# A change to a kernel

A Trainium2 kernel in raw Bass. Each change is traced through the code before it is run; then its result is given, and at the end why.

## The inputs

From the reference program:

~~~python
D_MODEL = 1024
BATCH = 1
SEQ = 128
DEPTH = 2
DEC_BATCH = 1
DEC_SEQ = 512
PAST_LEN = 128
GRID_W = 64
MIX_WIDTH = D_MODEL
CONV_CH = D_MODEL // 4
HYENA_CH = D_MODEL // 4
FOURIER_CH = D_MODEL // 4
HEAD_DIM = 64
N_Q_HEADS = (D_MODEL // 4) // HEAD_DIM
N_KV_HEADS = N_Q_HEADS // 2
Q_PER_KV = N_Q_HEADS // N_KV_HEADS
ATT_CH = N_Q_HEADS * HEAD_DIM
IN_COLS = 2 * CONV_CH + 3 * HYENA_CH + FOURIER_CH + (N_Q_HEADS + 2 * N_KV_HEADS) * HEAD_DIM
CONV_WIDTH = 31
SHORT_WIDTH = 3
HYENA_ORDER = 2
HYENA_EMB = 33
HYENA_FFN = 64
HYENA_DECAY_TARGET = 1e-2
HYENA_FAST_PCT = 0.3
HYENA_SLOW_PCT = 1.5
HYENA_SHIFT = 0.05
WINDOW = 128
ATT_BLOCK = 128
ROPE_BASE = 10000.0
N_GROUPS = 4
EXPERTS_PER_GROUP = 8
N_EXPERTS = N_GROUPS * EXPERTS_PER_GROUP
TOP_K = 2
D_EXPERT = 256
MOE_BLOCK = 256
N_MOD = 6
EPS = 1e-6
NEG_INF = -1e30
kernel_name = "hybrid_prefix_diffusion_trunk_step"
~~~

The reference program's inputs, by name, type and shape:

~~~text
x_prompt: float32 [1, 128, 1024]
x_sample: float32 [1, 512, 1024]
cache_k: float32 [1, 2, 128, 2, 64]
cache_v: float32 [1, 2, 128, 2, 64]
c: float32 [1, 1024]
c_ctx: float32 [1024]
ada_w: float32 [2, 1024, 6144]
ada_b: float32 [2, 6144]
norm1_g: float32 [2, 1024]
norm2_g: float32 [2, 1024]
w_in: float32 [2, 1024, 2048]
conv_dw_w: float32 [2, 31, 256]
conv_dw_b: float32 [2, 256]
conv_ln_g: float32 [2, 256]
conv_ln_b: float32 [2, 256]
hy_short_w: float32 [2, 3, 768]
hy_short_b: float32 [2, 768]
hy_fw1: float32 [2, 33, 64]
hy_fb1: float32 [2, 64]
hy_freq1: float32 [2, 64]
hy_fw2: float32 [2, 64, 64]
hy_fb2: float32 [2, 64]
hy_freq2: float32 [2, 64]
hy_fw3: float32 [2, 64, 1024]
hy_fb3: float32 [2, 1024]
hy_d: float32 [2, 2, 256]
attn_sink: float32 [2, 4]
w_out: float32 [2, 1024, 1024]
router_coarse_w: float32 [2, 1024, 4]
router_coarse_b: float32 [2, 4]
router_fine_w: float32 [2, 1024, 32]
router_fine_b: float32 [2, 32]
exp_gate: float32 [2, 32, 1024, 256]
exp_up: float32 [2, 32, 1024, 256]
exp_down: float32 [2, 32, 256, 1024]
norm_f_g: float32 [1024]
~~~

## The kernel

This version passes the check below. Parts that the changes do not touch are left out, as marked.

~~~python
import numpy as np
import concourse.bass as bass
from concourse import mybir
from contextlib import ExitStack
F32 = mybir.dt.float32
I32 = mybir.dt.int32
U32 = mybir.dt.uint32
ALU = mybir.AluOpType
ACT = mybir.ActivationFunctionType
AX = mybir.AxisListType
P = 128
D = 1024
# ... lines 13 to 15 left out
NT = T // P
DEPTH = 2
# ... lines 18 to 24 left out
NG, EPG, NE, FE = 4, 8, 32, 256
TOPK = 2
SLOTS = 2
# ... lines 28 to 30 left out
BR = 64
HALF = D // 2
NTHR = -(-T // BR)
NOVER = (T * TOPK - 1) // BR
NBLK = -(-(NE + NOVER) // SLOTS) * SLOTS
NSTAT = NE - 2 * SLOTS
# ... lines 37 to 89 left out
def trunk(nc, io, out):
    ctx = ExitStack()
    with ctx:
        def sem(name):
            return ctx.enter_context(nc.semaphore(name))
        def sb(name, shape, dt=F32):
            return ctx.enter_context(nc.sbuf_tensor(name, shape, dt))
        def at(base, off, *dims):
            n = int(np.prod(dims))
            v = base[:, off:off + n]
            if len(dims) == 1:
                return v
            names = "abcde"[:len(dims)]
            return v.rearrange("p (" + " ".join(names) + ") -> p " + " ".join(names),
                               **{x: d for x, d in zip(names[1:], dims[1:])})
        X = sb("X", [P, NT, D])
# ... lines 106 to 146 left out
        wgt_ = sb("wgt", [P, 2, NT])
        wgt = [wgt_[:, q, :] for q in range(2)]
        work = sb("work", [P, 8192])
        hflat = hT[:, :, :].rearrange("p k t -> p (k t)")
        yflat = yT[:, :, :].rearrange("p k t -> p (k t)")
# ... lines 152 to 179 left out
        feo = at(yflat, 0, 2, 2, 2, CH)
        fA = at(yflat, 2560, 2, 2, T)
        fm = at(yflat, 0, 2, T)
# ... lines 183 to 189 left out
        evod = [at(b, 2560, NT, 2, CH) for b in (yflat, hflat)]
        knew = at(yflat, 0, 2, NT, CH)
# ... lines 192 to 195 left out
        adarow = at(work, 7168, HALF)
        nbrow = [at(work, 5760 + l * P, P)[0:8 * KC, :] for l in range(DEPTH)]
        xn = [at(work, 2048, D), at(work, 6144, D)]
# ... lines 199 to 205 stand in the diff
        sg = at(work, 6144, SLOTS, FE)
        hid = at(work, 6656, SLOTS, FE)
        he = at(work, 7168, SLOTS, 2, BR)
        ycomb = [at(work, 2 * D * t, TOPK, D) for t in range(NT - 1)] + [at(yflat, 0, TOPK, D)]
        nfb = at(hflat, 2 * UNIT, D)
# ... lines 211 to 215 left out
        def rt(*dims):
            o = R[0]
            R[0] += int(np.prod(dims))
            return at(yflat, o, *dims)
        ohs = at(work, 6144, 2 * NT, P)
        lg = at(work, 7680, NT, 36)
        ebt = at(work, 2 * D, NE, NE)
# ... lines 223 to 232 left out
        gexp = kept(NT, NG)
# ... lines 234 to 238 left out
        both = kept(NT + 1, NE)
        before = kept(NT + 1, NE)
        assert R[0] <= 1120, R
        R[0] = 0
        gsum = rt(NT)
        ediff = rt(NT)
        emx = rt(NT)
        eden = rt(NT)
        ohr = rt(2 * NT, NE)
        over = rt(NE)
        cum = rt(NE)
        exc = rt(NE)
        thr = rt(NTHR)
        selr = rt(2, NT)
        sele = rt(2, NT)
        flo = rt(2, NT)
# ... lines 255 to 260 stand in the diff
        assert R[0] <= 3072, R
        ebi = sb("ebi", [P, NBLK], I32)
# ... lines 263 to 268 stand in the diff
        G_dram = nc.dram_tensor("g_scratch", (DEPTH, 2, 2, 2, HALF), F32, kind="Internal").ap()
        H_dram = nc.dram_tensor("h_scratch", (T, D), F32, kind="Internal").ap()
        K_dram = nc.dram_tensor("k_scratch", (2 * DEPTH, P, 2 * NT * CH), F32, kind="Internal").ap()
        Y_dram = nc.dram_tensor("y_scratch", (T * TOPK, D), F32, kind="Internal").ap()
# ... lines 273 to 290 left out
        dchain = sem("dchain")
# ... lines 292 to 358 left out
        gate_out = sem("gate_out")
        gate_in = sem("gate_in")
        wo_mm = sem("wo_mm")
        x_mid = sem("x_mid")
        hs_mm = sem("hs_mm")
        hs_ev = sem("hs_ev")
# ... lines 365 to 367 left out
        ro_exp = sem("ro_exp")
# ... lines 369 to 371 left out
        ro_tab = sem("ro_tab")
        ro_1h = sem("ro_1h")
# ... lines 374 to 379 stand in the diff
        xt_mm = sem("xt_mm")
        xe_ok = sem("xe_ok")
# ... lines 382 to 386 left out
        y_mm = sem("y_mm")
        ye_ok = sem("ye_ok")
# ... lines 389 to 391 left out
        d_yout = [sem(f"d_yout{s}") for s in range(SLOTS)]
        d_ic = sem("d_ic")
        d_xt = sem("d_xt")
        d_xe = sem("d_xe")
        d_g = sem("d_g")
        d_sg = sem("d_sg")
        d_hm = sem("d_hm")
        d_ht = sem("d_ht")
        d_he = sem("d_he")
        d_y = sem("d_y")
        d_ye = sem("d_ye")
        nop = sem("nop")
        over_range = range(d_wg[0].num, nop.num + 1)
        assert len(over_range) == 19, "the semaphores of the overflow loop lie in one range"
# ... lines 406 to 412 stand in the diff
        y_fin = sem("y_fin")
        per_layer = {s.num: n for s, n in (
# ... lines 415 to 421 left out
            (at_t, 20), (at_te, 20), (at_pv, 5), (at_o, 20), (yd_ok, 5),
            (hy_lay, 3), (hy_phase, 2), (hy_sine, 2), (hy_f, 10), (hy_raw, 10), (hy_abs, 10), (hy_eo, 10), (hy_norm, 2),
# ... lines 424 to 436 stand in the diff
        def wbuf(j, *dims):
            return at(ring[:, j % 4, :], 0, *dims)
        def w_count(l, j):
            return 16 * (2 + 3 * l + j // 4) + 16 * ((j % 4 == 3) * l + (j == OUT_U + 3)) + l * 32 * uses(0, gu_units, j % 4, NSTAT)
# ... lines 441 to 453 left out
        def dn_count(l, n):
            q = dn_slot(l, n)
            earlier = 16 * l * uses(0, dn_units, q, NSTAT) if q < SLOTS else 16 * apos.count(4)
# ... lines 457 to 476 left out
        def filter_parameters(eng, l):
            for dst, src in (
# ... lines 479 to 487 left out
                eng.dma_start(dst, src).then_inc(fpar_in, 16)
        @block.sync
        def _(sp):
# ... lines 491 to 512 left out
            def out_unit(l, j):
# ... lines 514 to 517 left out
                if j == 3:
                    w = io["w_out"][l][3 * CH:4 * CH, :].rearrange("(g r d) n -> g d r n", g=2, r=2)
                    for g in range(2):
                        sp.dma_start(wbuf(OUT_U + j, 2, D)[g * HD:(g + 1) * HD], w[g]).then_inc(w_full[j % 4], 16)
                    return
                w = io["w_out"][l].rearrange("(i p) n -> p i n", p=P)
                sp.dma_start(wbuf(OUT_U + j, 2, D), w[:, 2 * j:2 * j + 2, :]).then_inc(w_full[j % 4], 16)
# ... lines 525 to 531 left out
                    sp.dma_start(qkrot[32 * b:32 * b + 32, :, :], qkraw[32 * (b ^ 1):32 * (b ^ 1) + 32, :, 0:LS]).then_inc(at_rot, 16)
            def gates_out(l):
                sp.wait_ge(mods_ok, nth(l, mods_ok, 8))
# ... lines 535 to 542 stand in the diff
            sp.dma_start(X[:, 0:4, :], io["x_sample"][0].rearrange("(t p) d -> p t d", p=P)).then_inc(x_in, 16)
            sp.dma_start(X[:, 4, :], io["x_prompt"][0]).then_inc(x_in, 16)
            for dst, name in ((win, "win"), (fwd_s, "fwd_s"), (fwd_p, "fwd_p")):
                table(dst, name, win_in)
            for p in range(8):
                ada_piece(p)
            for l in range(DEPTH):
                if l == 0:
                    in_unit(l, 0)
                    in_unit(l, 1)
                    for dst, name in ((mix_p, "mix_p"), (mix_c, "mix_c"), (mix_s, "mix_s")):
                        table(dst, name, tab_in)
# ... lines 555 to 559 left out
                if l == 0:
                    for dst, name in ((rope, "rope"), (inv_p, "inv_p"), (iota, "iota")):
                        table(dst, name, tab_in)
# ... lines 563 to 589 left out
                if l == 0:
                    for p in range(27, 33):
# ... lines 592 to 598 stand in the diff
                        ada_piece(p)
                def gate_up_in(n, e, done):
# ... lines 601 to 605 left out
                def gate_up_next(n):
                    gate_up_in(n, l * NE + n, gu_sem(l, n) if n < NSTAT else d_wg[n % SLOTS])
                def down_next(n):
                    down_in(n, l * NE + n, dn_sem(l, n) if n < NSTAT else d_wd[n % SLOTS])
# ... lines 610 to 617 left out
                sp.wait_ge(wo_mm, nth(l, wo_mm, 10))
                gate_up_next(0)
                down_next(0)
# ... lines 621 to 627 stand in the diff
                for n in range(NSTAT + SLOTS - ahead_d):
                    if n + ahead_d == NSTAT and l > 0:
                        sp.wait_ge(over_clear, l)
                    if n + ahead_g < NSTAT + SLOTS:
                        sp.wait_ge(g_mm, nth(l, g_mm, n + 1))
                        gate_up_next(n + ahead_g)
                    sp.wait_ge(y_mm, nth(l, y_mm, n + 1))
                    down_next(n + ahead_d)
                sp.wait_ge(ro_tab, l + 1)
                turns = sp.value_load(nturn[0:1, 0:1], min_val=SLOTS, max_val=(NBLK - NSTAT) // SLOTS)
                with sp.Fori(1, turns) as j:
                    for s in range(SLOTS):
                        e = sp.value_load(ebi[0:1, bass.ds(j * SLOTS + (s + NSTAT), 1)], min_val=0, max_val=NE - 1)
                        sp.wait_ge(d_g, j * SLOTS + (s - 1))
                        gate_up_in(NSTAT + s, l * NE + e, d_wg[s])
                        sp.wait_ge(d_y, j * SLOTS + (s - 1))
# ... lines 644 to 650 stand in the diff
                    sp.wait_ge(d_yout[s], turns * 16 + 16)
                yrow = Y_dram.rearrange("(t p k) d -> t p (k d)", p=P, k=TOPK)
                for t in range(NT):
                    sp.dma_start(ycomb[t].rearrange("p k d -> p (k d)"), yrow[t]).then_inc(yc_in[t], 16)
                if l + 1 < DEPTH:
                    in_unit(l + 1, 0)
                    in_unit(l + 1, 1)
                if l + 1 < DEPTH:
                    sp.wait_ge(over_done, 4 * (l + 1))
                    sp.sem_clear(over_range)
                    sp.sem_inc(over_clear)
            for t in range(NT):
                sp.wait_ge(y_fin, t + 1)
                dst = out["y_sample"][0, t * P:(t + 1) * P, :] if t < 4 else out["y_prompt"][0]
                sp.dma_start(dst, X[:, t, :]).then_inc(out_st, 16)
# ... lines 666 to 668 left out
        def _(pool):
            def parameters(l):
                for dst, src in (
# ... lines 672 to 683 left out
                    pool.dma_start(dst, src).then_inc(par_in, 16)
# ... lines 685 to 708 left out
            for l in range(DEPTH):
                for r0, name in ((0, "ada_b"), (6 * KC, "norm1_g"), (7 * KC, "norm2_g")):
                    src = io[name][l].rearrange("(r p) -> r p", p=P)
                    pool.dma_start(nbrow[l][r0:r0 + src.shape[0], :], src).then_inc(cond_in, 16)
# ... lines 713 to 729 left out
            for l in range(DEPTH):
# ... lines 731 to 762 left out
                for n in range(NSTAT):
# ... lines 764 to 769 left out
                    pool.wait_ge(ye_ok, nth(l, ye_ok, n + 1))
# ... lines 771 to 776 left out
                turns = pool.value_load(nturn[0:1, 0:1], min_val=SLOTS, max_val=(NBLK - NSTAT) // SLOTS)
                with pool.Fori(0, turns) as j:
                    for s in range(SLOTS):
                        pool.wait_ge(d_xg[s], j * 16 + 16)
                        pool.sem_inc(nop)
                        pool.wait_ge(d_yout[s], j * 16 + 16)
                        pool.sem_inc(nop)
                        pool.tensor_copy(icol[:, s, 0:1], tabs[:, 0, bass.ds(j * SLOTS + (SLOTS + s + NSTAT), 1)])
                        pool.tensor_copy(icol[:, s, 1:2], tabs[:, 1, bass.ds(j * SLOTS + (s + NSTAT), 1)]).then_inc(d_ic, 1)
                        pool.wait_ge(d_ic, j * SLOTS + (s + 1))
                        pool.sem_inc(nop)
                        pool.wait_ge(d_xt, j * SLOTS + (s + 1))
                        pool.sem_inc(nop)
                        gather_rows(s, icol[:, s, 0:1], d_xg[s])
                        pool.wait_ge(d_ye, j * SLOTS + (s + 2))
                        pool.sem_inc(nop)
                        scatter_rows(s, icol[:, s, 1:2], d_yout[s])
                for s in range(SLOTS):
                    pool.wait_ge(d_xg[s], turns * 16 + 16)
                    pool.sem_inc(nop)
                    pool.wait_ge(d_yout[s], turns * 16 + 16)
                    pool.sem_inc(nop)
                if l + 1 < DEPTH:
                    pool.dma_reset(over_range)
                    pool.sem_inc(over_done)
# ... lines 802 to 804 left out
        def _(pe):
# ... lines 806 to 883 left out
            def columns_of_x(l, n, t, banks):
# ... lines 885 to 887 left out
                for q in range(2):
                    for i in range(4):
                        k, dst = 4 * q + i, ps[:, banks[q], i * P:(i + 1) * P]
# ... lines 891 to 920 left out
            for l in range(DEPTH):
# ... lines 922 to 1143 left out
                def rows_of_h(t):
                    for q in range(2):
                        for i in range(4):
                            last = tr(ps[:, 2 + q, i * P:(i + 1) * P], hT[:, 4 * q + i, t * P:(t + 1) * P], ident)
                        last.then_inc(hs_mm, 1)
# ... lines 1149 to 1151 left out
                for t in range(NT):
                    for h in range(2):
                        n = 2 * t + h
                        if n >= 4:
                            pe.wait_ge(x_mid, nth(l, x_mid, 2 * (n - 4) + 1))
                        for k in range(KC):
                            last = mm(ps[:, (4, 6, 7, 0)[n % 4], :], yT[:, k, t * P:(t + 1) * P],
                                      wo[k // 2][:, k % 2, h * HALF:(h + 1) * HALF], start=(k == 0), stop=(k == KC - 1))
                            if k == KC - 1:
                                last.then_inc(wo_mm, 1)
# ... lines 1162 to 1171 left out
                        if h == 0 and t >= 1:
                            if t >= 2:
                                pe.wait_ge(hs_ev, nth(l, hs_ev, 2 * (t - 1)))
# ... lines 1175 to 1182 left out
                pe.wait_ge(hs_ev, nth(l, hs_ev, 2 * (NT - 1)))
                rows_of_h(NT - 1)
                pe.wait_ge(ro_oh, l + 1)
                pe.wait_ge(x_mid, nth(l, x_mid, 20))
# ... lines 1187 to 1189 left out
                pe.wait_ge(hs_ev, nth(l, hs_ev, 10))
                for n in range(2 * NT):
                    if n % NT == 0:
# ... lines 1193 to 1198 stand in the diff
                        last = tr(ps[:, 0, k * P:(k + 1) * P], xg[:, s, k * P:(k + 1) * P], ident)
                    return last
                def gate_up(s, n):
                    w = [units[i].rearrange("p (k f) -> p k f", k=KC) for i in gu_units[l][gu_slot(l, n)]]
                    for k in range(KC):
                        h, kb = k // 4, k % 4
                        for q in range(2):
                            last = mm(ps[BR * q:BR * q + BR, 1, 0:FE], xe[:, s, kb, BR * h:BR * h + BR], w[q][:, k, :],
                                      start=(k == 0), stop=(k == KC - 1))
                    return last
                def hidden_in(s):
                    for k in range(2):
                        last = tr(ps[:, 2, k * BR:(k + 1) * BR], hid[BR:P, s, k:FE:2], ident[BR:P, BR:P])
                    return last
                def down(s, n):
                    wd = units[dn_units[l][dn_slot(l, n)]].rearrange("p (k d) -> p k d", k=2)
                    for k in range(2):
                        for h in range(2):
                            last = mm(ps[BR * h:BR * h + BR, 3, :], he[:, s, k, :], wd[:, k, HALF * h:HALF * h + HALF],
# ... lines 1218 to 1221 left out
                for n in range(NSTAT):
# ... lines 1223 to 1252 left out
                    if n or l:
                        pe.wait_ge(ye_ok, nth(l, ye_ok, n))
                    down(s, n).then_inc(y_mm, 1)
                pe.wait_ge(ye_ok, nth(l, ye_ok, NSTAT))
                if l > 0:
                    pe.wait_ge(over_clear, l)
                turns = pe.value_load(nturn[0:1, 0:1], min_val=SLOTS, max_val=(NBLK - NSTAT) // SLOTS)
                pe.wait_ge(d_xg[0], 16)
                rows_in(0).then_inc(d_xt, 1)
                with pe.Fori(0, turns) as j:
                    for s in range(SLOTS):
                        i = j * SLOTS + (s + 1)
                        pe.wait_ge(d_xe, i)
                        pe.wait_ge(d_wg[s], j * 32 + 32)
                        gate_up(s, NSTAT + s).then_inc(d_g, 1)
# ... lines 1268 to 1273 left out
                        pe.sem_inc(nop)
# ... lines 1275 to 1277 left out
                        pe.wait_ge(d_ye, i)
                        down(s, NSTAT + s).then_inc(d_y, 1)
                pe.wait_ge(d_ye, turns * SLOTS + 1)
                if l + 1 < DEPTH:
                    pe.sem_inc(over_done)
# ... lines 1283 to 1291 left out
        def _(act):
            A = nc.scalar.activation
            def scaled_rows(l, n, t):
                act.wait_ge(st_dg, norm_event(l, n, t) + 1)
                rows = ycomb[t][:, 1, :] if l and n == 0 else xn[t % 2]
                A(rows, X[:, t, :], ACT.Copy, scale=stat[:, 2, n, t:t + 1]).then_inc(xn_ok, 1)
            def statistics(l, n, t, out_):
                e = norm_event(l, n, t)
                A(out_, X[:, t, :], ACT.Square, accum_out=stat[:, 0, n, t:t + 1]).then_inc(st_sq, 1)
                act.wait_ge(st_sq, e + 1)
                A(stat[:, 1, n, t:t + 1], stat[:, 0, n, t:t + 1], ACT.Sqrt, bias=epsc[:, :], scale=1.0 / D).then_inc(st_rt, 1)
            def modulate(l, n, t, bank):
# ... lines 1304 to 1306 left out
                for i in range(4):
                    last = A(hT[:, i, t * P:(t + 1) * P], ps[:, bank, i * P:(i + 1) * P], ACT.Identity,
                             scale=gain[:, l, n, i, g:g + 1], bias=mods[:, l, 2 * n, i, g:g + 1])
                last.then_inc(h_act, 1)
            def ada_rows(l, b):
                act.wait_ge(a_used, 24 * l + 8 * b + 8)
                r0, r1 = ((0, P), (64, P), (0, 64))[b]
                A(adarow[r0:r1, :], ps[r0:r1, 5, :], ACT.Copy).then_inc(row_ev, 1)
# ... lines 1315 to 1323 left out
            def filter_even(l, o, f):
# ... lines 1325 to 1328 left out
                A(ek[l][:, f, :, :], ps[:, FB, :].rearrange("p (q c) -> p q c", q=2), ACT.Copy).then_inc(hy_es, 1)
            def filter_store(l, o):
# ... lines 1331 to 1334 left out
                A(knew[:, :, 4, :], ps[:, FB, :].rearrange("p (q c) -> p q c", q=2), ACT.Copy).then_inc(hy_ke, 1)
# ... lines 1336 to 1346 left out
            def raw_rows(t):
                act.wait_ge(n_mm, 2 * t + 1)
                A(hT[:, 0:4, t * P:(t + 1) * P], ps[:, (0, 2)[t % 2], :].rearrange("p (k t) -> p k t", k=4), ACT.Copy).then_inc(h_act, 1)
# ... lines 1350 to 1378 left out
            for l in range(DEPTH):
# ... lines 1380 to 1396 left out
                for t in range(NT):
                    act.wait_ge(fo_x, nth(l, fo_x, t + 1))
                    A(fX[:, t, :], ps[:, t, 0:CH], ACT.Copy).then_inc(fo_xe, 1)
# ... lines 1400 to 1419 left out
                A(kraw[:, 0:LS], ps[:, 4, :], ACT.Copy).then_inc(at_ev, 1)
                A(kraw[:, LS:T], ps[:, 2, P:2 * P], ACT.Copy).then_inc(at_ev, 1)
                act.wait_ge(at_mm, nth(l, at_mm, 4))
                A(vtok[:, 0:4, :], ps[:, 6, :].rearrange("p (t c) -> p t c", t=4), ACT.Copy).then_inc(at_ev, 1)
                act.wait_ge(at_mm, nth(l, at_mm, 5))
                A(vtok[:, 4, :], ps[:, 7, P:2 * P], ACT.Copy)
                A(kvo[:, :, :], ps[:, 7, 0:256].rearrange("p (q c) -> p q c", q=2), ACT.Copy).then_inc(at_ev, 1)
                for c in range(2):
                    act.wait_ge(fo_b, nth(l, fo_b, c + 1))
                    A(fm[:, c, 0:LS], ps[:, 3 + c, :], ACT.Copy)
                    A(fm[:, c, LS:T], ps[:, 5 + c, 0:LP], ACT.Copy).then_inc(fo_be, 1)
# ... lines 1431 to 1437 left out
                for m in range(6):
                    last = A(u[m][:, LS:T], ps[:, (3, 6)[m // 4], m % 4 * P:(m % 4 + 1) * P], ACT.Identity,
                             scale=tap(m, 1), bias=tap(m, 3))
# ... lines 1441 to 1456 left out
                def middle_tap(m):
                    act.wait_ge(hy_u, nth(l, hy_u, m + 2))
                    A(u[m][:, 0:LS], ps[:, 7, :], ACT.Identity, scale=tap(m, 1), bias=tap(m, 3)).then_inc(hy_u1, 1)
# ... lines 1460 to 1463 left out
                for i in range(NT):
                    nk = (3, 4, 4, 3, 1)[i]
                    for h in range(4):
# ... lines 1467 to 1469 left out
                        A(probT[:, h, 0:nk * P], ps[:, 4 + h % 2, 0:nk * P], ACT.Copy).then_inc(at_te, 1)
# ... lines 1471 to 1476 left out
                for o in range(2):
                    for c in range(2):
                        act.wait_ge(hy_zt, nth(l, hy_zt, 2 * o + c + 1))
                        A(zs[:, 0:4, c * P:(c + 1) * P], ps[:, c, :].rearrange("p (t c) -> p t c", t=4), ACT.Copy)
                        A(zs[:, 4, c * P:(c + 1) * P], ps[:, 2 + c, 0:P], ACT.Copy).then_inc(hy_z, 1)
                    for f in range(2):
                        act.wait_ge(hy_fz, nth(l, hy_fz, 3 * o + 2 + f))
                        A(ez[:, f, :, :], ps[:, 2 * f, :].rearrange("p (q c) -> p q c", q=2), ACT.Copy).then_inc(hy_ez, 1)
# ... lines 1485 to 1487 left out
                def store_rows(t):
                    for q in range(2):
                        act.wait_ge(hs_mm, nth(l, hs_mm, 2 * t + q + 1))
                        if q == 0 and (l or t >= 2):
                            act.wait_ge(hs_st[t % 2], nth(l, hs_st[t % 2], 16 * (t // 2)))
                        A(htok[:, t % 2, :].rearrange("p (b k a) -> p k a b", b=KC, k=KC)[:, 4 * q:4 * q + 4, :, :],
                          ps[:, 2 + q, :].rearrange("p (k a b) -> p k a b", k=4, b=KC), ACT.Copy).then_inc(hs_ev, 1)
                    act.wait_ge(hs_ev, nth(l, hs_ev, 2 * t + 2))
                    act.dma_start(H_dram[t * P:(t + 1) * P, :], htok[:, t % 2, :]).then_inc(hs_st[t % 2], 16)
                for t in range(NT):
                    act.wait_ge(x_mid, nth(l, x_mid, 4 * t + 4))
# ... lines 1499 to 1511 left out
                A(gexp[:, :, :], gt[:, :, :], ACT.Exp).then_inc(ro_exp, 1)
                act.wait_ge(ro_sub, nth(l, ro_sub, 2))
                A(emx[:, :], ediff[:, :], ACT.Exp).then_inc(ro_exp, 1)
# ... lines 1515 to 1520 left out
                def rows_out(s):
                    return A(xe[:, s, :, :], ps[:, 0, :].rearrange("p (k t) -> p k t", k=4), ACT.Copy)
                act.wait_ge(xt_mm, nth(l, xt_mm, 1))
                rows_out(0).then_inc(xe_ok, 1)
                for n in range(NSTAT):
                    s = n % SLOTS
                    act.wait_ge(g_mm, nth(l, g_mm, n + 1))
                    A(sg[BR:P, s, :], ps[0:BR, 1, 0:FE], ACT.Silu).then_inc(sg_ok, 1)
# ... lines 1529 to 1538 stand in the diff
                        elif n == 5:
                            filter_sine(l + 1, 1)
                        elif 6 <= n < 6 + NT:
# ... lines 1542 to 1548 left out
                        elif n in (20, 21):
                            filter_even(l + 1, 1, n - 20)
                        elif n == 22:
# ... lines 1552 to 1558 stand in the diff
                with act.Fori(0, turns) as j:
                    for s in range(SLOTS):
                        act.wait_ge(d_g, j * SLOTS + (s + 1))
# ... lines 1562 to 1582 stand in the diff
                        modulate(l + 1, 0, t - 2, (4, 6)[t % 2])
                    if t < NT:
                        act.wait_ge(x_new, nth(l, x_new, t + 1))
                        statistics(l + 1, 0, t, ycomb[t][:, 1, :])
        @block.vector
        def _(dve):
            V = nc.vector
            chain = [0]
            def step(ins):
                chain[0] += 1
                ins.then_inc(dchain, 1)
                dve.wait_ge(dchain, chain[0])
            def bc(ap, n):
                return ap.rearrange("p (a b) -> p a b", b=1).to_broadcast([P, ap.shape[1], n])
            def row(ap, n):
                return ap.rearrange("p (b a) -> p b a", b=1).to_broadcast([P, n, ap.shape[1]])
            def root(l, n, t):
                e = norm_event(l, n, t)
                dve.wait_ge(st_rt, e + 1)
                return V.reciprocal(stat[:, 2, n, t:t + 1], stat[:, 1, n, t:t + 1])
# ... lines 1603 to 1610 left out
            def add_bias(l, slot_, part, src):
                V.tensor_tensor(mods[:, l, slot_, :, :], src, bc(nb[:, l, part, :], 2), ALU.add).then_inc(mods_ok, 1)
            def norm_gain(l, n, ready):
                dve.wait_ge(mods_ok, nth(l, mods_ok, ready))
                V.scalar_tensor_tensor(out=gain[:, l, n, :, :], in0=mods[:, l, 2 * n + 1, :, :], scalar=1.0,
                                       in1=bc(nb[:, l, 6 + n, :], 2), op0=ALU.add, op1=ALU.mult).then_inc(mods_ok, 1)
            def conditioning(l, b):
# ... lines 1618 to 1623 left out
                if b == 0:
                    src = ps[:, (4, 2)[l], :].rearrange("p (q j r) -> p j q r", q=4, j=4)
                    for part in range(2):
                        add_bias(l, part, part, src[:, 2 * part:2 * part + 2, :, 0:2])
                else:
                    src = ps[:, 5, 0:256].rearrange("p (q j r) -> p j q r", q=4, j=2)
# ... lines 1630 to 1673 left out
            def filter_norm(l, o):
                dve.wait_ge(hy_norm, 2 * l + o + 1)
                step(V.tensor_scalar(rnorm[:, o, :], ps[:, FB + 1, 0:4], EPS, None, ALU.add))
                V.reciprocal(rnorm[:, o, :], rnorm[:, o, :]).then_inc(hy_rn, 1)
# ... lines 1678 to 1708 left out
            for l in range(DEPTH):
# ... lines 1710 to 1851 left out
                def residual(t, h):
# ... lines 1853 to 1855 left out
                    dve.wait_ge(wo_mm, nth(l, wo_mm, n + 1))
                    V.tensor_tensor(rtmp[:, h, :], ps[:, (4, 6, 7, 0)[n % 4], :], g1b[:, g, cols], ALU.mult).then_inc(x_mid, 1)
                    dve.wait_ge(x_mid, nth(l, x_mid, 2 * n + 1))
                    V.tensor_tensor(X[:, t, cols], X[:, t, cols], rtmp[:, h, :], ALU.add).then_inc(x_mid, 1)
                def choose(a, b):
# ... lines 1861 to 1876 left out
                    for g in range(NG):
                        last = V.tensor_tensor(lfm[:, a:b, g * EPG:(g + 1) * EPG], lf[:, :, g * EPG:(g + 1) * EPG],
                                               goh[:, a:b, g:g + 1].to_broadcast([P, n, EPG]), ALU.add)
                    step(last)
                    for q in range(2):
                        step(V.tensor_reduce(top[q][:, a:b], m_, AX.X, ALU.max))
                        step(V.tensor_tensor(l_, m_, bc(top[q][:, a:b], NE), ALU.is_lt))
                        step(V.scalar_tensor_tensor(out=l_, in0=l_, scalar=1000.0, in1=ids, op0=ALU.mult, op1=ALU.add))
                        step(V.tensor_reduce(tidx[:, q, a:b], l_, AX.X, ALU.min))
                        step(V.tensor_tensor(oh[:, q, a:b, :], ids, bc(tidx[:, q, a:b], NE), ALU.is_equal))
# ... lines 1887 to 1898 left out
                dve.wait_ge(gate_in, nth(l, gate_in, 16))
# ... lines 1900 to 1912 left out
                    root(l, 1, t).then_inc(st_dg, 1)
                modulate(l, 1, NT - 1, 0)
# ... lines 1915 to 1920 stand in the diff
                ohf = oh.rearrange("p q t e -> p q (t e)")
                ohe = oh.rearrange("p q t e -> p (q t) e")
                step(V.tensor_scalar(extra, ps[:, 4, NT * NE:(NT + 1) * NE], -1.0, 0.0, ALU.add, ALU.max))
                V.tensor_tensor(ohr.rearrange("p (q t) e -> p q (t e)", q=2), ohf, row(rank, 2), ALU.mult)
                step(V.tensor_scalar(extra, extra, BR.bit_length() - 1, None, ALU.arith_shift_right))
                V.tensor_copy(over[:, :], extra)
                step(V.tensor_reduce(selr.rearrange("p a b -> p (a b)"), ohr, AX.X, ALU.add))
# ... lines 1928 to 1932 left out
                step(V.tensor_reduce(sele.rearrange("p a b -> p (a b)"), ohr, AX.X, ALU.add))
# ... lines 1934 to 1939 left out
                step(V.tensor_tensor(ft, bc(sr, NTHR - 1), row(thr[:, 1:NTHR], 2 * NT), ALU.is_ge))
                step(V.tensor_reduce(fl, ft, AX.X, ALU.add))
                V.scalar_tensor_tensor(out=sr, in0=fl, scalar=-float(BR), in1=sr, op0=ALU.mult, op1=ALU.add)
# ... lines 1943 to 1946 left out
                step(V.tensor_tensor(ohb[:, :, :], row(iota[:, 0:NBLK + SLOTS], 2 * NT), bc(bk, NBLK + SLOTS), ALU.is_equal))
                V.tensor_tensor(ohb[:, :, :], ohb[:, :, :], bc(iota[:, P:P + 2 * NT], NBLK + SLOTS), ALU.mult)
# ... lines 1949 to 1954 stand in the diff
                V.tensor_copy(ebi[:, 0:NE], iota[:, 0:NE])
                V.tensor_scalar(ebi[:, NE:NBLK], ebf[:, :], float(NE - 1), None, ALU.min)
                step(V.tensor_scalar(nturn[:, 1:2], cum[:, NE - 1:NE], float(NE - NSTAT + 1), None, ALU.add))
# ... lines 1958 to 1960 left out
                slots = ps[:, 7, 0:NBLK + SLOTS]
                step(V.tensor_scalar(tabz[:, :], slots, 0.0, 8192.0, ALU.is_equal, ALU.mult))
                step(V.scalar_tensor_tensor(out=tabf[:, :], in0=slots, scalar=-1.0, in1=tabz[:, :], op0=ALU.add, op1=ALU.add))
                step(V.tensor_copy(tabi[:, 1, :], tabf[:, :]))
                step(V.tensor_scalar(tabi[:, 0, :], tabi[:, 1, :], 1, 1, ALU.arith_shift_right, ALU.logical_shift_left))
# ... lines 1966 to 1983 stand in the diff
                        elif n == 4:
                            filter_sine(l + 1, 1)
# ... lines 1986 to 1998 left out
                            filter_norm(l + 1, 1)
                        elif n == 24:
# ... lines 2001 to 2030 stand in the diff
                    elif 1 <= t <= NT:
                        i = t - 1
                        if i == 0:
                            dve.wait_ge(tab_in, 160)
# ... lines 2035 to 2042 stand in the diff
          "exp_down norm_f_g").split()
OUTPUTS = {"y_prompt": (1, LP, D), "y_sample": (1, LS, D), "state_k": (1, DEPTH, LP, 2, HD),
           "state_v": (1, DEPTH, LP, 2, HD)}
def program(nc, arrays):
    io = {}
    for name, a in arrays.items():
        io[name] = nc.dram_tensor("in_" + name, a.shape, mybir.dt.from_np(a.dtype), kind="ExternalInput").ap()
# ... lines 2050 to 2060 left out
~~~

## The check

Each version is built for the chip and then run in the instruction-level simulator with its race detector on. The run must end, and the outputs must be finite and agree with the reference within bounds. A version can fail by a data race, a semaphore race, a deadlock, NaN or inf, wrong values, a read of memory that it has not written, or a refusal by the build. The simulator fills memory that was never written with NaN and refuses most reads of bytes that still belong to an earlier tile.

## Change 1, to the kernel above

~~~diff
--- before.py
+++ after.py
@@ -199,7 +199,8 @@
         g1b = at(work, 0, 2, D)
         rtmp = at(work, 3072, 2, HALF)
         htok = at(work, 4096, 2, D)
-        g2b = at(yflat, 3072, 2, D)
+        g2h = at(yflat, 3072, 2, HALF)
+        geff = at(yflat, 4096, SLOTS, HALF)
         xg = at(work, 0, SLOTS, HALF)
         xe = at(work, 1024, SLOTS, 4, 2 * BR)
         ye = at(work, 2048, SLOTS, HALF)
@@ -255,6 +256,7 @@
         flt = rt(2, NT, NTHR - 1)
         ohb = rt(2 * NT, NBLK + SLOTS)
         blk = rt(2, NT)
+        ohw = rt(2 * NT, NBLK + SLOTS)
         ebf = rt(NBLK - NE)
         tabf = rt(NBLK + SLOTS)
         tabz = rt(NBLK + SLOTS)
@@ -263,6 +265,8 @@
         nturn = sb("nturn", [P, 2], I32)
         tabs = sb("tabs", [P, 2, NBLK + SLOTS], I32)
         tabi = sb("tabi", [P, 2, NBLK + SLOTS], I32)
+        wsl = sb("wsl", [P, 2, NBLK + SLOTS])
+        wcol = sb("wcol", [P, SLOTS, 2])
         halfi = sb("halfi", [P, 1], I32)
         icol = sb("icol", [P, SLOTS, 2], I32)
         ps = ctx.enter_context(nc.psum_tensor("ps", [P, 8, 512], F32))
@@ -374,6 +378,7 @@
         ro_tm = sem("ro_tm")
         ro_tok = sem("ro_tok")
         ro_w = sem("ro_w")
+        ro_wm = sem("ro_wm")
         wd_full = [sem(f"wd_full{s}") for s in range(SLOTS)]
         xg_in = [sem(f"xg_in{s}") for s in range(SLOTS)]
         y_out = [sem(f"y_out{s}") for s in range(SLOTS)]
@@ -406,7 +411,6 @@
         over_done = sem("over_done")
         over_clear = sem("over_clear")
         yc_in = [sem(f"yc_in{t}") for t in range(NT)]
-        yc_first = sem("yc_first")
         yc_sum = sem("yc_sum")
         x_new = sem("x_new")
         out_st = sem("out_st")
@@ -424,13 +428,13 @@
             (hy_rn, 2), (hy_k, 6), (hy_es, 4), (hy_kd, 4), (hy_ke, 2), (hy_sum, 14), (k_out, 32), (k_in, 32),
             (hy_u, 7), (hy_u1, 7), (hy_uc, 7), (hy_zt, 4), (hy_z, 4), (hy_dz, 4), (hy_fz, 6), (hy_ez, 4),
             (hy_y, 6), (hy_inv, 4), (hy_zn, 4),
-            (gate_out, 64), (gate_in, 32), (wo_mm, 10), (x_mid, 20), (hs_mm, 10), (hs_ev, 10),
+            (gate_out, 64), (gate_in, 48), (wo_mm, 10), (x_mid, 20), (hs_mm, 10), (hs_ev, 10),
             (hs_st[0], 48), (hs_st[1], 32), (ro_mm, 5), (ro_lg, 2), (ro_sub, 2), (ro_exp, 2), (ro_oh, 1), (ro_rank, 1), (ro_tab, 1),
             (ro_1h, 2), (ro_tm, 1), (ro_tok, 1), (ro_w, 1),
             (xg_in[0], 8 * NSTAT), (xg_in[1], 8 * NSTAT), (y_out[0], 8 * NSTAT - 16), (y_out[1], 8 * NSTAT - 16),
             (xt_mm, NSTAT), (xe_ok, NSTAT), (g_mm, NSTAT), (sg_ok, NSTAT), (hm_ok, NSTAT), (ht_mm, NSTAT),
             (he_ok, NSTAT), (y_mm, NSTAT), (ye_ok, NSTAT),
-            *((s, 16) for s in yc_in), (yc_first, 5), (yc_sum, 10), (x_new, 5))}
+            *((s, 16) for s in yc_in), (ro_wm, 1), (yc_sum, 5), (x_new, 5))}
         def nth(l, s, n):
             return per_layer[s.num] * l + n
         CONV_U, FOUR_U, ATT_U, HY_U, OUT_U = 0, 2, 3, 5, 8
@@ -535,8 +539,8 @@
                 for r in range(2):
                     for g in range(2):
                         sp.dma_start(G_dram[l, r, g], grow[64 * r + g:64 * r + 64:32, l, :]).then_inc(gate_out, 16)
-            def gate_rows(l, r, dst):
-                src = G_dram[l, r].rearrange("(a g) h c -> a (g h c)", a=1).to_broadcast([P, 2 * D])
+            def gate_rows(l, dst):
+                src = G_dram[l, 0].rearrange("(a g) h c -> a (g h c)", a=1).to_broadcast([P, 2 * D])
                 sp.dma_start(dst.rearrange("p g d -> p (g d)"), src).then_inc(gate_in, 16)
             table(feat, "feat", const_in)
             table(sq, "sq", const_in)
@@ -592,7 +596,7 @@
                         ada_piece(p)
                 sp.wait_ge(hy_y, nth(l, hy_y, 6))
                 sp.wait_ge(gate_out, nth(l, gate_out, 64))
-                gate_rows(l, 0, g1b)
+                gate_rows(l, g1b)
                 if l == 0:
                     sp.wait_ge(hy_zn, nth(l, hy_zn, 4))
                     for p in range(33, 48):
@@ -621,7 +625,9 @@
                 sp.wait_ge(a_used, 24 * DEPTH)
                 gate_up_next(1)
                 down_next(1)
-                gate_rows(l, 1, g2b)
+                for h in range(2):
+                    src = G_dram[l, 1:2, :, h, :].to_broadcast([BR, 2, HALF])
+                    sp.dma_start(g2h[BR * h:BR * h + BR, :, :], src).then_inc(gate_in, 16)
                 if l:
                     sp.wait_ge(hs_mm, nth(l, hs_mm, 10))
                     gate_up_next(3)
@@ -644,7 +650,6 @@
                         down_in(NSTAT + s, l * NE + e, d_wd[s])
                 if l + 1 == DEPTH:
                     sp.dma_start(nfb, io["norm_f_g"].rearrange("(a d) -> a d", a=1).to_broadcast([P, D])).then_inc(tab_in, 16)
-                sp.wait_ge(ro_w, l + 1)
                 sp.wait_ge(k_out, 16 * 2 * DEPTH)
                 for s in range(SLOTS):
                     sp.wait_ge(y_out[s], nth(l + 1, y_out[s], 0))
@@ -1193,6 +1198,15 @@
                         pe.wait_ge(ro_1h, nth(l, ro_1h, n // NT + 1))
                     last = mm(ps[:, 7, 0:NBLK + SLOTS], ohs[:, n, :], ohb[:, n, :], start=(n == 0), stop=(n == 2 * NT - 1))
                 last.then_inc(ro_tm, 1)
+                pe.wait_ge(ro_w, l + 1)
+                for q in range(2):
+                    for t in range(NT - 1):
+                        mm(ps[:, 7, P:P + NBLK + SLOTS], ohs[:, q * NT + t, :], ohw[:, q * NT + t, :],
+                           start=(q + t == 0), stop=(q * NT + t == 2 * NT - 2))
+                for q in range(2):
+                    last = mm(ps[:, 7, 2 * P:2 * P + NBLK + SLOTS], ohs[:, q * NT + NT - 1, :], ohw[:, q * NT + NT - 1, :],
+                              start=(q == 0), stop=(q == 1))
+                last.then_inc(ro_wm, 1)
                 pe.wait_ge(ro_tok, l + 1)
                 def rows_in(s):
                     for k in range(4):
@@ -1529,10 +1543,6 @@
                     if n + 1 < NSTAT:
                         act.wait_ge(xt_mm, nth(l, xt_mm, n + 2))
                         rows_out(1 - s).then_inc(xe_ok, 1)
-                    act.wait_ge(y_mm, nth(l, y_mm, n + 1))
-                    if n >= SLOTS:
-                        act.wait_ge(y_out[s], nth(l, y_out[s], 16 * (n // SLOTS)))
-                    A(ye[:, s, :], ps[:, 3, :], ACT.Copy).then_inc(ye_ok, 1)
                     if l + 1 < DEPTH:
                         if n == 3:
                             filter_sine(l + 1, 0)
@@ -1552,7 +1562,6 @@
                             filter_store(l + 1, 1)
                 if l > 0:
                     act.wait_ge(over_clear, l)
-                act.sem_inc(d_ye)
                 turns = act.value_load(nturn[0:1, 0:1], min_val=SLOTS, max_val=(NBLK - NSTAT) // SLOTS)
                 act.wait_ge(d_xt, 1)
                 rows_out(0).then_inc(d_xe, 1)
@@ -1562,21 +1571,10 @@
                         A(sg[BR:P, s, :], ps[0:BR, 1, 0:FE], ACT.Silu).then_inc(d_sg, 1)
                         act.wait_ge(d_xt, j * SLOTS + (s + 2))
                         rows_out(1 - s).then_inc(d_xe, 1)
-                        act.wait_ge(d_y, j * SLOTS + (s + 1))
-                        act.wait_ge(d_yout[s], j * 16 + 16)
-                        A(ye[:, s, :], ps[:, 3, :], ACT.Copy).then_inc(d_ye, 1)
                 if l + 1 < DEPTH:
                     act.sem_inc(over_done)
                 A(stat[:, 1, 0, 0:1], epsc[:, :], ACT.Sqrt)
-                act.wait_ge(ro_w, l + 1)
-                def weigh(t):
-                    act.wait_ge(yc_in[t], nth(l, yc_in[t], 16))
-                    A(ycomb[t][:, 0, :], ycomb[t][:, 0, :], ACT.Copy, scale=wgt[0][:, t:t + 1]).then_inc(yc_first, 1)
-                weigh(0)
-                weigh(1)
                 for t in range(NT + 2):
-                    if t + 2 < NT:
-                        weigh(t + 2)
                     if l + 1 < DEPTH and 1 <= t <= NT:
                         scaled_rows(l + 1, 0, t - 1)
                     if l + 1 < DEPTH and t >= 2:
@@ -1915,6 +1913,12 @@
                 choose(EARLY, NT)
                 V.tensor_tensor(ediff[:, :], top[1][:, :], top[0][:, :], ALU.subtract).then_inc(ro_sub, 1)
                 V.tensor_scalar(thr[:, :], iota[:, 0:NTHR], float(BR), None, ALU.mult)
+                dve.wait_ge(ro_exp, nth(l, ro_exp, 1))
+                step(V.tensor_reduce(gsum[:, :], gexp[:, :, :], AX.X, ALU.add))
+                dve.wait_ge(ro_exp, nth(l, ro_exp, 2))
+                step(V.scalar_tensor_tensor(out=eden[:, :], in0=emx[:, :], scalar=1.0, in1=gsum[:, :], op0=ALU.add, op1=ALU.mult))
+                step(V.reciprocal(wgt[0][:, :], eden[:, :]))
+                step(V.tensor_tensor(wgt[1][:, :], wgt[0][:, :], emx[:, :], ALU.mult))
                 dve.wait_ge(ro_rank, l + 1)
                 rank = ps[:, 4, 0:NT * NE]
                 extra = tabi[:, 0, 0:NE]
@@ -1949,6 +1953,10 @@
                 for q in range(2):
                     V.tensor_tensor(ohs[:, q * NT:(q + 1) * NT, :], row(iota[:, 0:P], NT), bc(sr[:, q * NT:(q + 1) * NT], P),
                                     ALU.is_equal).then_inc(ro_1h, 1)
+                dve.wait_ge(ro_1h, nth(l, ro_1h, 2))
+                V.scalar_tensor_tensor(out=ohw[:, :, :], in0=ohb[:, :, :], scalar=0.0,
+                                       in1=bc(wgt_[:, :, :].rearrange("p q t -> p (q t)"), NBLK + SLOTS),
+                                       op0=ALU.is_gt, op1=ALU.mult).then_inc(ro_w, 1)
                 eover = ebt[:, 0:NBLK - NE, :]
                 step(V.tensor_tensor(eover, row(cum[:, :], NBLK - NE), bc(iota[:, 0:NBLK - NE], NE), ALU.is_le))
                 step(V.tensor_reduce(ebf[:, :], eover, AX.X, ALU.add))
@@ -1966,18 +1974,24 @@
                 step(V.tensor_scalar(tabi[:, 1, :], tabi[:, 1, :], 1, None, ALU.logical_shift_left))
                 V.tensor_tensor(tabs[:, :, :], tabi[:, :, :], halfi[:, 0:1].rearrange("p (a b) -> p a b", b=1)
                                 .to_broadcast([P, 2, NBLK + SLOTS]), ALU.bitwise_or).then_inc(ro_tok, 1)
-                dve.wait_ge(ro_exp, nth(l, ro_exp, 1))
-                step(V.tensor_reduce(gsum[:, :], gexp[:, :, :], AX.X, ALU.add))
-                dve.wait_ge(ro_exp, nth(l, ro_exp, 2))
-                step(V.scalar_tensor_tensor(out=eden[:, :], in0=emx[:, :], scalar=1.0, in1=gsum[:, :], op0=ALU.add, op1=ALU.mult))
-                step(V.reciprocal(wgt[0][:, :], eden[:, :]))
-                V.tensor_tensor(wgt[1][:, :], wgt[0][:, :], emx[:, :], ALU.mult).then_inc(ro_w, 1)
+                dve.wait_ge(ro_wm, l + 1)
+                step(V.tensor_copy(wsl[:, :, :], ps[:, 7, P:3 * P].rearrange("p (g n) -> p g n", g=2)[:, :, 0:NBLK + SLOTS]))
+                dve.wait_ge(gate_in, nth(l, gate_in, 48))
+                def slot_gates(s, columns):
+                    step(V.tensor_scalar(geff[:, s, :], g2h[:, 1, :], columns[:, 1:2], None, ALU.mult))
+                    step(V.scalar_tensor_tensor(out=geff[:, s, :], in0=g2h[:, 0, :], scalar=columns[:, 0:1], in1=geff[:, s, :],
+                                                op0=ALU.mult, op1=ALU.add))
                 for n in range(NSTAT):
                     s = n % SLOTS
+                    slot_gates(s, wsl[:, :, n])
                     dve.wait_ge(sg_ok, nth(l, sg_ok, n + 1))
                     V.tensor_tensor(hid[BR:P, s, :], sg[BR:P, s, :], ps[BR:P, 1, 0:FE], ALU.mult).then_inc(hm_ok, 1)
                     dve.wait_ge(ht_mm, nth(l, ht_mm, n + 1))
                     V.tensor_copy(he[:, s, :, :].rearrange("p k t -> p (k t)"), ps[:, 2, 0:2 * BR]).then_inc(he_ok, 1)
+                    dve.wait_ge(y_mm, nth(l, y_mm, n + 1))
+                    if n >= SLOTS:
+                        dve.wait_ge(y_out[s], nth(l, y_out[s], 16 * (n // SLOTS)))
+                    V.tensor_tensor(ye[:, s, :], ps[:, 3, :], geff[:, s, :], ALU.mult).then_inc(ye_ok, 1)
                     if l + 1 < DEPTH:
                         if n == 2:
                             filter_sine(l + 1, 0)
@@ -2001,30 +2015,31 @@
                             small_parameters(l + 1)
                 if l > 0:
                     dve.wait_ge(over_clear, l)
+                dve.sem_inc(d_ye)
                 turns = dve.value_load(nturn[0:1, 0:1], min_val=SLOTS, max_val=(NBLK - NSTAT) // SLOTS)
                 with dve.Fori(0, turns) as j:
                     for s in range(SLOTS):
                         i = j * SLOTS + (s + 1)
+                        step(V.tensor_copy(wcol[:, s, :], wsl[:, :, bass.ds(j * SLOTS + (s + NSTAT), 1)]))
+                        slot_gates(s, wcol[:, s, :])
                         dve.wait_ge(d_sg, i)
                         V.tensor_tensor(hid[BR:P, s, :], sg[BR:P, s, :], ps[BR:P, 1, 0:FE], ALU.mult).then_inc(d_hm, 1)
                         dve.wait_ge(d_ht, i)
                         V.tensor_copy(he[:, s, :, :].rearrange("p k t -> p (k t)"), ps[:, 2, 0:2 * BR]).then_inc(d_he, 1)
+                        dve.wait_ge(d_y, i)
+                        dve.wait_ge(d_yout[s], j * 16 + 16)
+                        V.tensor_tensor(ye[:, s, :], ps[:, 3, :], geff[:, s, :], ALU.mult).then_inc(d_ye, 1)
                 if l + 1 < DEPTH:
                     dve.sem_inc(over_done)
-                dve.wait_ge(gate_in, nth(l, gate_in, 32))
                 for t in range(NT + 2):
                     if t < NT:
-                        dve.wait_ge(yc_first, nth(l, yc_first, t + 1))
-                        V.scalar_tensor_tensor(out=ycomb[t][:, 0, :], in0=ycomb[t][:, 1, :], scalar=wgt[1][:, t:t + 1],
-                                               in1=ycomb[t][:, 0, :], op0=ALU.mult, op1=ALU.add).then_inc(yc_sum, 1)
+                        dve.wait_ge(yc_in[t], nth(l, yc_in[t], 16))
+                        V.tensor_tensor(X[:, t, :], X[:, t, :], ycomb[t][:, 0, :], ALU.add).then_inc(yc_sum, 1)
                     if 1 <= t <= NT:
                         if l + 1 < DEPTH:
                             root(l + 1, 0, t - 1).then_inc(st_dg, 1)
                         else:
                             step(root(DEPTH, 0, t - 1))
-                    if t < NT:
-                        dve.wait_ge(yc_sum, nth(l, yc_sum, 2 * t + 1))
-                        V.tensor_tensor(ycomb[t][:, 0, :], ycomb[t][:, 0, :], g2b[:, t // 4, :], ALU.mult).then_inc(yc_sum, 1)
                     if l + 1 < DEPTH:
                         if t >= 2:
                             modulate(l + 1, 0, t - 2, (5, 7)[t % 2])
@@ -2035,8 +2050,8 @@
                         V.scalar_tensor_tensor(out=X[:, i, :], in0=X[:, i, :], scalar=stat[:, 2, 0, i:i + 1], in1=nfb,
                                                op0=ALU.mult, op1=ALU.mult).then_inc(y_fin, 1)
                     if t < NT:
-                        dve.wait_ge(yc_sum, nth(l, yc_sum, 2 * t + 2))
-                        V.tensor_tensor(X[:, t, :], X[:, t, :], ycomb[t][:, 0, :], ALU.add).then_inc(x_new, 1)
+                        dve.wait_ge(yc_sum, nth(l, yc_sum, t + 1))
+                        V.tensor_tensor(X[:, t, :], X[:, t, :], ycomb[t][:, 1, :], ALU.add).then_inc(x_new, 1)
 INPUTS = ("x_prompt x_sample cache_k cache_v c c_ctx ada_w ada_b norm1_g norm2_g w_in conv_dw_w conv_dw_b "
           "conv_ln_g conv_ln_b hy_short_w hy_short_b hy_fw1 hy_fb1 hy_freq1 hy_fw2 hy_fb2 hy_freq2 hy_fw3 hy_fb3 "
           "hy_d attn_sink w_out router_coarse_w router_coarse_b router_fine_w router_fine_b exp_gate exp_up "
~~~

### Trace

1. The diff, hunk by hunk.
- `g2b` becomes `g2h` (yflat 3072..4096) and `geff` (yflat 4096..5120).
- New `ohw` scratch; `ebf`, `tabf`, `tabz` shift.
- New SBUF tensors `wsl` [P,2,54] and `wcol` [P,2,2].
- `ro_wm` is added, `yc_first` removed; `gate_in` 48, `yc_sum` 5, `ro_wm` 1 per layer.
- `gate_rows` serves only `g1b`; two half-partition DMAs fill `g2h`. SP loses its `ro_w` wait.
- PE adds ten matmuls into bank 7, columns 128..181 and 256..309.
- ACT loses the `ye` evacuations, the initial `d_ye` and `weigh`.
- DVE computes `wgt` earlier, then `ohw`, `wsl`, `geff`, and evacuates `ye`. The tail becomes two additions into X.

2. Sizes. NOVER = 1279//64 = 19, NBLK = 52, NBLK+SLOTS = 54, NTHR = 10. The scratch sum is 20 + 320 + 96 + 10 + 30 + 90 + 540 + 10 + 540 + 20 + 54 + 54 = 1784, below `assert R[0] <= 3072`. `geff` ends at 4096 + 2*512 = 5120, exactly the 8*640 of yflat. SBUF grows by 108 + 4 floats, 448 bytes per partition, which is small.

3. Weights before use. `gexp` and `emx` are awaited by `ro_exp` 1 and 2. ACT produces the second after `ro_sub` 2, which DVE signals earlier through `choose(EARLY, NT)` and the `ediff` instruction. No cycle. All four results use `step`, so `ohw` reads finished `wgt`. The flattened order q,t equals the `ohb` order q*NT+t. `dve.wait_ge(ro_1h, nth(l, ro_1h, 2))` waits for the two `ohs` compares, which follow the `ohb` product on the same in-order queue, so `ohb` is complete. The product uses `iota[:, P:P+2*NT]`, and in `tabz` a zero in `slots` means an empty slot, so `is_gt 0` selects occupied entries.

4. Values. Sample tiles 0..3 of each q fill the columns from 128; tile 4 fills those from 256. `wsl[:,0]` pairs with `g2h[:,0]` and `wsl[:,1]` with `g2h[:,1]`, as the former `g2b[:, t // 4, :]` did. `down` puts output half h on partitions 64h..64h+63, and the DMA puts `G_dram[l,1,:,h,:]` there. Adding both rows of `ycomb` to X gives the same sum by distributivity. No value fault appears.

5. Is bank 7 ordered? PE signals `ro_tm`, then meets only `pe.wait_ge(ro_w, l + 1)` before writing `ps[:, 7, P:...]`. DVE raises `ro_w` with `ohw`, before it reads `slots = ps[:, 7, 0:NBLK + SLOTS]` in the `tabz` and `tabf` steps. Nothing makes PE wait for those reads; `ro_tok` is awaited only after the new matmuls. The columns are disjoint, but bank and quadrants are the same. The Trainium skill's PSUM page says a TensorE write against a VectorE read of one bank and quadrant collides even at different columns. This pair is unordered, so it is a possible bank conflict. PE may finish early while DVE works on `eover`, but no semaphore ensures it.

6. Gate counters. Layer 0: `g1b` gives 16, `g2h` two times 16, total 48. The layer 1 wait for `g1b` is 48+16 = 64. The `g2h` DMAs follow `wo_mm` 10, which lies behind residual work that needs the first gate. `geff[s]` at n+2 is rewritten after several `step` waits on the same engine following `ye(n)`. Both close.

7. The static loop: at n=0, DVE builds `geff[0]`, waits `sg_ok`, `ht_mm`, `y_mm`, then writes `ye[0]`. At n=2 it waits `y_out[0]` 16. At n=27, s=1, it waits 16*13 = 208. PE waits `ye_ok` n before `down`, and Pool consumes the same counts. ACT now runs ahead only to the next `g_mm`, for which PE needs no later ACT step. Bank evacuation by filters depends on left-out lines.

8. The overflow loop: DVE supplies the initial `d_ye` after `over_clear`; PE waits `d_ye` i = 1, and DVE raises it to 2 after `d_y` 1. With turns = 2 the final value is 1 + 4 = 5 = turns*SLOTS+1. Four `over_done` increments remain per non-final layer. No deadlock.

9. Which order went away with the ACT evacuation? In each trip ACT executes `rows_out(1 - s).then_inc(d_xe, 1)`. Formerly it next executed the `ye` copy with `d_ye`, so anyone seeing that `d_ye` also knew the `xe` write was finished. Now DVE increments `d_ye`. In the final trip with turns = 2, j = 1, s = 1: ACT waits `d_xt` 5, then `rows_out(0)` writes `xe[:, 0]` and raises `d_xe` to 5. PE waits `d_xe` at i = 1..4 only. The value 5 has no printed waiter: after the loop PE prints only the `d_ye` wait.

10. Who writes those bytes next? `xe = at(work, 1024, ...)`, so slot 0 is work 1024..1536. `ycomb[0] = at(work, 0, TOPK, D)` covers work 0..2048. SP issues the `ycomb[0]` load after `k_out`, `y_out` and `d_yout[s] >= turns*16+16`. The last `d_yout` comes from the scatter gated by `d_ye` of the last block, now DVE's. That chain passes through `d_g`, `d_sg`, `d_hm`, `d_ht`, `d_he`, `d_y`: its ACT link is `d_sg`, issued before `rows_out(0)`. Could `over_done` help? ACT increments it after the loop, but SP waits for it only after issuing the `ycomb` loads. The extra prefetch write to `xe[0]` is therefore unordered with the DMA write over it, in both layers.

11. Does the tail order `X` and `ycomb`? DVE waits `yc_in[t]`, adds row 0 and signals `yc_sum` t+1, waits it, then adds row 1 and signals `x_new`. ACT overwrites `ycomb[t][:, 1, :]` in `statistics` only after `x_new`. This closes. SP's removed `ro_w` wait also loses nothing, since the weight arithmetic is upstream of the scatters.

12. Ranking: the bank 7 overlap of PE writes and DVE table reads comes first in each layer; the `xe[0]` write against the `ycomb[0]` DMA follows and overlaps actual bytes. Both lack an ordering edge. Values and counters otherwise hold, so the forecast is a data race.

Verdict before the run: it fails with a data race (chance of passing: 10 in 100).

### Result

The version failed with a data race.

~~~text
PsumBankConflict: PSUM bank conflict (core 0): DVE READ(ps) and the earlier PE WRITE(ps) both use PSUM bank 7, partitions 0-31, and nothing orders them: the earlier instruction is PE instruction #1078 and engine DVE is only synchronized with PE instructions through #1069.
Prior Instruction I-2947 :  PE Matmult out=[dt.float32@ps_set+3840:[[4096, 128], [1, 54]]] in=[dt.float32@yT_set+1332:[[5120, 128], [1, 54]], dt.float32@work_set+6656:[[8192, 128], [1, 128]]] start_tensor_calc=True stop_tensor_calc=False tile_size=(128, 128) tile_position=(0, 0) 
Current Instruction I-8097 : DVE TensorScalarPtr wait:S[ro_tm]>=1 out=[dt.float32@yT_set+1730:[[5120, 128], [1, 54]]] in=[dt.float32@ps_set+3584:[[4096, 128], [1, 54]], 0, 8192] op0=AluOpType.is_equal reverse0=False op1=AluOpType.mult reverse1=False apply_transpose=False is_tensor_scalar_addr=False is_scalar_tensor_tensor=False is_tensor_tensor_scan=False negate_second_output=False  update:S[dchain]++1
~~~

## Trying a fix

Step 5 found it: PE #1078 writes bank 7 while DVE's `tabz` read is synchronized only through #1069; `ro_tok` must precede the matmuls. Two more orders are mended: step 10's `xe[0]`, and `step` inside `Fori`, whose fixed `dchain` counts are already met in the second turn.

~~~diff
--- before.py
+++ after.py
@@ -655,4 +655,5 @@
                     sp.wait_ge(y_out[s], nth(l + 1, y_out[s], 0))
                     sp.wait_ge(d_yout[s], turns * 16 + 16)
+                sp.wait_ge(d_xe, turns * SLOTS + 1)
                 yrow = Y_dram.rearrange("(t p k) d -> t p (k d)", p=P, k=TOPK)
                 for t in range(NT):
@@ -1200,4 +1201,5 @@
                 last.then_inc(ro_tm, 1)
                 pe.wait_ge(ro_w, l + 1)
+                pe.wait_ge(ro_tok, l + 1)
                 for q in range(2):
                     for t in range(NT - 1):
@@ -1208,5 +1210,4 @@
                               start=(q == 0), stop=(q == 1))
                 last.then_inc(ro_wm, 1)
-                pe.wait_ge(ro_tok, l + 1)
                 def rows_in(s):
                     for k in range(4):
@@ -2018,13 +2019,19 @@
                 dve.sem_inc(d_ye)
                 turns = dve.value_load(nturn[0:1, 0:1], min_val=SLOTS, max_val=(NBLK - NSTAT) // SLOTS)
+                step(V.tensor_copy(wcol[:, 0, :], wsl[:, :, NSTAT]))
                 with dve.Fori(0, turns) as j:
                     for s in range(SLOTS):
                         i = j * SLOTS + (s + 1)
-                        step(V.tensor_copy(wcol[:, s, :], wsl[:, :, bass.ds(j * SLOTS + (s + NSTAT), 1)]))
-                        slot_gates(s, wcol[:, s, :])
+                        V.tensor_scalar(geff[:, s, :], g2h[:, 1, :], wcol[:, s, 1:2], None, ALU.mult)
                         dve.wait_ge(d_sg, i)
                         V.tensor_tensor(hid[BR:P, s, :], sg[BR:P, s, :], ps[BR:P, 1, 0:FE], ALU.mult).then_inc(d_hm, 1)
+                        dve.wait_ge(d_hm, i)
+                        V.scalar_tensor_tensor(out=geff[:, s, :], in0=g2h[:, 0, :], scalar=wcol[:, s, 0:1], in1=geff[:, s, :],
+                                               op0=ALU.mult, op1=ALU.add)
+                        V.tensor_copy(wcol[:, 1 - s, :].rearrange("p (a b) -> p a b", b=1),
+                                      wsl[:, :, bass.ds(j * SLOTS + (s + NSTAT + 1), 1)])
                         dve.wait_ge(d_ht, i)
                         V.tensor_copy(he[:, s, :, :].rearrange("p k t -> p (k t)"), ps[:, 2, 0:2 * BR]).then_inc(d_he, 1)
+                        dve.wait_ge(d_he, i)
                         dve.wait_ge(d_y, i)
                         dve.wait_ge(d_yout[s], j * 16 + 16)
~~~

`ro_tok` follows both DVE reads and needs no `ro_wm`, so the bank 7 pair is ordered without a cycle. SP waits for the last `d_xe`, turns*SLOTS+1. In the loop, `d_hm` and `d_he` prove each gate step finished; the column fetched ahead reaches at most 52 of 54. The main risk is a filter order in left-out lines that leaned on ACT's former `y_mm` wait. Success is more likely than not. Chance of passing: 68 in 100.

The patched version passed the check.

The run confirms that the patched version passes in the simulator; it was not run on a chip. Waiting for `ro_tok` cures the bank conflict. The matmuls can no longer overlap the table steps after `tabf`, the last read of the earlier bank 7 result; a signal right there would also do. The `d_xe` wait and the `Fori` rewrite were not tested alone, so no run shows that either is needed.

## Why change 1 failed

The deciding rule is the PSUM page of the Trainium skill: two engines in one bank and quadrant at once collide, even at different columns. In the passing kernel PE's next printed step after `ro_tm` was the `ro_tok` wait, which protected the reads. On a chip an overlap raises error 1004 and mostly corrupts the read. Whether the timing overlaps is not run.

The trace in hindsight. The forecast was right. Step 5 decided it, with the exact engines, bank, read and missing edge.

Step 12 is false in "Values and counters otherwise hold": `step` inside `dve.Fori` waits on a Python constant. Each trip adds 2*3 = 6 to `dchain`, but Python counts 6 once. With turns at least 2, second-trip waits are already met and later ones run 6*(turns-1) early. Steps 6 to 8 never tested this. The reason in step 3, that `step` finishes `wgt`, therefore fails in layer 1, though the `ro_1h` wait before `ohw` still orders that read on the in-order engine. The first run stopped at the bank conflict, and the patched version no longer has these waits in the loop, so no run tests the fault alone.

The second fault, steps 9 and 10, agrees with the printed code: no printed wait covers the last `d_xe`, `turns * SLOTS + 1`, before SP loads `ycomb[0]`. The patched version adds that wait; the fault without it was not run separately. Step 3's use of `is_gt 0` rests on left-out contents of `iota`.

To carry over. When a change adds matmuls to a PSUM bank and quadrant that another engine still reads or writes, check that PE is ordered after the last of those accesses, even if the columns are disjoint. When a change puts a constant-count wait helper inside a runtime loop, count the semaphore on the second trip.
